# Prologue rework: sum of squares, issue order of the first weight tiles and key pages, bias prefetch, top-k interleave

A Trainium2 kernel in raw Bass, reviewed for correctness before it was run.

## The reference

~~~python
import math
import jax, jax.numpy as jnp
from jax import lax
import numpy as np
D_MODEL = 2048
BATCH = 1
SEQ = 512
DEPTH = 1
DEC_BATCH = 8
DEC_SEQ = 8
PAST_LEN = 512
PAGE_SIZE = 128
N_ATT_HEADS = 8
ATT_HEAD_DIM = 128
ATT_WIDTH = N_ATT_HEADS * ATT_HEAD_DIM
N_IDX_HEADS = 16
IDX_DIM = 64
TOPK_MAX = 256
N_SSM_HEADS = 16
SSM_HEAD_DIM = 64
SSM_WIDTH = N_SSM_HEADS * SSM_HEAD_DIM
N_SSM_GROUPS = 2
SSM_STATE = 128
CONV_W = 4
CONV_DIM = SSM_WIDTH + 2 * N_SSM_GROUPS * SSM_STATE
SSD_CHUNK = 128
MIX_WIDTH = ATT_WIDTH + SSM_WIDTH
IN_WIDTH = 3 * ATT_WIDTH + N_IDX_HEADS * IDX_DIM + IDX_DIM + N_IDX_HEADS + SSM_WIDTH + CONV_DIM + N_SSM_HEADS
FFN_HIDDEN = -(-8 * D_MODEL // (3 * 256)) * 256
N_BUCKETS = 32
MAX_DISTANCE = 128
NORM_EPS = 1e-6
PROMPT_QBLOCK = 64
SAMPLE_QBLOCK = 1
kernel_name = "hymba_dsa_ssd_decoder_step"
def _split_points():
    sizes = [ATT_WIDTH, ATT_WIDTH, ATT_WIDTH, N_IDX_HEADS * IDX_DIM, IDX_DIM, N_IDX_HEADS,
             SSM_WIDTH, CONV_DIM, N_SSM_HEADS]
    return [int(s) for s in np.cumsum(sizes)[:-1]]
def rmsnorm(x, g):
    xf = x.astype(jnp.float32)
    y = xf * lax.rsqrt(jnp.mean(xf * xf, axis=-1, keepdims=True) + NORM_EPS)
    return (y * g.astype(jnp.float32)).astype(x.dtype)
def t5_bucket(rel):
    max_exact = N_BUCKETS // 2
    relf = jnp.maximum(rel, 1).astype(jnp.float32)
    large = max_exact + (jnp.log(relf / max_exact) / math.log(MAX_DISTANCE / max_exact)
                         * (N_BUCKETS - max_exact)).astype(jnp.int32)
    large = jnp.minimum(large, N_BUCKETS - 1)
    return jnp.where(rel < max_exact, rel, large)
def indexer_topk(qi, w, kidx, qpos, topk):
    s = jax.nn.relu(jnp.einsum('bqhd,bld->bqhl', qi, kidx))
    score = jnp.einsum('bqhl,bqh->bql', s, w).astype(jnp.float32)
    allowed = jnp.arange(kidx.shape[1], dtype=jnp.int32)[None, :] <= qpos[:, None]
    score = jnp.where(allowed[None], score, -jnp.inf)
    _, idx = lax.top_k(score, topk)
    return idx
def sparse_attend(q, k_sel, v_sel, idx, qpos, rel_bias):
    logits = jnp.einsum('bqhd,bqkhd->bqhk', q, k_sel).astype(jnp.float32) * (ATT_HEAD_DIM ** -0.5)
    rel = qpos[None, :, None] - idx
    bias = rel_bias[t5_bucket(jnp.maximum(rel, 0))]
    logits = logits + jnp.moveaxis(bias, -1, 2).astype(jnp.float32)
    logits = jnp.where((rel >= 0)[:, :, None, :], logits, -jnp.inf)
    p = jax.nn.softmax(logits, axis=-1)
    return jnp.einsum('bqhk,bqkhd->bqhd', p.astype(v_sel.dtype), v_sel)
def _gather_rows(a, i):
    return jax.vmap(lambda ab, ib: ab[ib])(a, i)
def dsa_prompt(q, k, v, qi, w, kidx, rel_bias):
    B, S = q.shape[:2]
    topk = min(TOPK_MAX, S // 4)
    nb = S // PROMPT_QBLOCK
    def blk(xs):
        qb, qib, wb, qpos = xs
        idx = indexer_topk(qib, wb, kidx, qpos, topk)
        return sparse_attend(qb, _gather_rows(k, idx), _gather_rows(v, idx), idx, qpos, rel_bias)
    to_blocks = lambda a: jnp.moveaxis(a.reshape(B, nb, PROMPT_QBLOCK, *a.shape[2:]), 1, 0)
    qpos = jnp.arange(S, dtype=jnp.int32).reshape(nb, PROMPT_QBLOCK)
    out = lax.map(blk, (to_blocks(q), to_blocks(qi), to_blocks(w), qpos))
    return jnp.moveaxis(out, 0, 1).reshape(B, S, ATT_WIDTH)
def dsa_sample(q, k_new, v_new, qi, w, kidx_new, cache_k, cache_v, cache_kidx, page_table, rel_bias):
    B, T = q.shape[:2]
    n_pages = page_table.shape[1]
    past = n_pages * PAGE_SIZE
    kidx_past = cache_kidx[page_table].reshape(B, past, IDX_DIM)
    kidx_all = jnp.concatenate([kidx_past, kidx_new], axis=1)
    topk = min(TOPK_MAX, (past + T) // 4)
    def gather(cache, new, idx):
        in_past = idx < past
        pidx = jnp.minimum(idx, past - 1)
        phys = jnp.take_along_axis(page_table, (pidx // PAGE_SIZE).reshape(B, -1), axis=1).reshape(idx.shape)
        rows_past = cache[phys, pidx % PAGE_SIZE]
        rows_new = _gather_rows(new, jnp.clip(idx - past, 0, T - 1))
        return jnp.where(in_past[..., None, None], rows_past, rows_new)
    nb = T // SAMPLE_QBLOCK
    def blk(xs):
        qb, qib, wb, qpos = xs
        idx = indexer_topk(qib, wb, kidx_all, qpos, topk)
        return sparse_attend(qb, gather(cache_k, k_new, idx), gather(cache_v, v_new, idx), idx, qpos, rel_bias)
    to_blocks = lambda a: jnp.moveaxis(a.reshape(B, nb, SAMPLE_QBLOCK, *a.shape[2:]), 1, 0)
    qpos = (past + jnp.arange(T, dtype=jnp.int32)).reshape(nb, SAMPLE_QBLOCK)
    out = lax.map(blk, (to_blocks(q), to_blocks(qi), to_blocks(w), qpos))
    return jnp.moveaxis(out, 0, 1).reshape(B, T, ATT_WIDTH)
def causal_conv(xbc, conv_w, conv_b, prefix):
    T = xbc.shape[1]
    xp = jnp.concatenate([prefix.astype(xbc.dtype), xbc], axis=1)
    out = conv_b + sum(xp[:, j:j + T] * conv_w[j] for j in range(CONV_W))
    return jax.nn.silu(out), xp[:, -(CONV_W - 1):]
def ssd_scan(x, dt, A, Bm, Cm, h0, chunk):
    Bsz, T = x.shape[:2]
    nc = T // chunk
    rep = N_SSM_HEADS // N_SSM_GROUPS
    f32 = jnp.float32
    Bh = jnp.repeat(Bm.astype(f32), rep, axis=2)
    Ch = jnp.repeat(Cm.astype(f32), rep, axis=2)
    a = dt * A
    to_chunks = lambda t: jnp.moveaxis(t.reshape(Bsz, nc, chunk, *t.shape[2:]), 1, 0)
    causal = jnp.tril(jnp.ones((chunk, chunk), dtype=bool))
    def step(h, xs):
        xc, dtc, ac, Bc, Cc = xs
        acum = jnp.cumsum(ac, axis=1)
        seg = acum[:, :, None, :] - acum[:, None, :, :]
        decay = jnp.exp(jnp.where(causal[None, :, :, None], seg, -jnp.inf))
        cb = jnp.einsum('bihn,bjhn->bijh', Cc, Bc)
        y_intra = jnp.einsum('bijh,bjh,bjhp->bihp', cb * decay, dtc, xc)
        y_inter = jnp.einsum('bihn,bhpn->bihp', Cc, h) * jnp.exp(acum)[..., None]
        last = acum[:, -1]
        wts = jnp.exp(last[:, None, :] - acum) * dtc
        h_new = h * jnp.exp(last)[..., None, None] + jnp.einsum('bjh,bjhn,bjhp->bhpn', wts, Bc, xc)
        return h_new, y_intra + y_inter
    h_fin, ys = lax.scan(step, h0.astype(f32),
                         (to_chunks(x.astype(f32)), to_chunks(dt), to_chunks(a), to_chunks(Bh), to_chunks(Ch)))
    y = jnp.moveaxis(ys, 0, 1).reshape(Bsz, T, N_SSM_HEADS, SSM_HEAD_DIM)
    return y, h_fin
def layer(x, att_fn, conv_prefix, h0, chunk, norm_attn, w_in, idx_k_norm, conv_w, conv_b,
          dt_bias, a_log, d_skip, ssm_norm, w_out, norm_ffn, w_gate, w_up, w_down):
    B, T, _ = x.shape
    u = rmsnorm(x, norm_attn)
    proj = u @ w_in
    q, k, v, qi, ki, wi, z, xbc, dtr = jnp.split(proj, _split_points(), axis=-1)
    q = q.reshape(B, T, N_ATT_HEADS, ATT_HEAD_DIM)
    k = k.reshape(B, T, N_ATT_HEADS, ATT_HEAD_DIM)
    v = v.reshape(B, T, N_ATT_HEADS, ATT_HEAD_DIM)
    qi = qi.reshape(B, T, N_IDX_HEADS, IDX_DIM)
    ki = rmsnorm(ki, idx_k_norm)
    att = att_fn(q, k, v, qi, wi, ki)
    xc, conv_tail = causal_conv(xbc, conv_w, conv_b, conv_prefix)
    xs = xc[..., :SSM_WIDTH].reshape(B, T, N_SSM_HEADS, SSM_HEAD_DIM)
    Bm = xc[..., SSM_WIDTH:SSM_WIDTH + N_SSM_GROUPS * SSM_STATE].reshape(B, T, N_SSM_GROUPS, SSM_STATE)
    Cm = xc[..., SSM_WIDTH + N_SSM_GROUPS * SSM_STATE:].reshape(B, T, N_SSM_GROUPS, SSM_STATE)
    dt = jax.nn.softplus(dtr.astype(jnp.float32) + dt_bias.astype(jnp.float32))
    A = -jnp.exp(a_log.astype(jnp.float32))
    y, h_fin = ssd_scan(xs, dt, A, Bm, Cm, h0, chunk)
    y = (y + d_skip.astype(jnp.float32)[:, None] * xs.astype(jnp.float32)).astype(x.dtype)
    y = rmsnorm(y.reshape(B, T, SSM_WIDTH) * jax.nn.silu(z), ssm_norm)
    h = x + jnp.concatenate([att, y], axis=-1) @ w_out
    f = rmsnorm(h, norm_ffn)
    h = h + (jax.nn.silu(f @ w_gate) * (f @ w_up)) @ w_down
    return h, k, v, ki, conv_tail, h_fin.astype(h0.dtype)
def setup_inputs(seed: int = 0) -> dict:
    key = jax.random.key(seed)
    ks = jax.random.split(key, 24)
    f32 = jnp.float32
    n_pages = PAST_LEN // PAGE_SIZE
    used = DEC_BATCH * n_pages
    n_phys = used + max(1, used // 4)
    nrm = lambda k, shape, s: s * jax.random.normal(k, shape, f32)
    dt0 = jnp.exp(jax.random.uniform(ks[14], (DEPTH, N_SSM_HEADS), f32, math.log(1e-3), math.log(1e-1)))
    return {
        "x_prompt": nrm(ks[0], (BATCH, SEQ, D_MODEL), 1.0),
        "x_sample": nrm(ks[1], (DEC_BATCH, DEC_SEQ, D_MODEL), 1.0),
        "cache_k": nrm(ks[2], (DEPTH, n_phys, PAGE_SIZE, N_ATT_HEADS, ATT_HEAD_DIM), 1.0),
        "cache_v": nrm(ks[3], (DEPTH, n_phys, PAGE_SIZE, N_ATT_HEADS, ATT_HEAD_DIM), 1.0),
        "cache_kidx": nrm(ks[4], (DEPTH, n_phys, PAGE_SIZE, IDX_DIM), 1.0),
        "state_conv": nrm(ks[5], (DEPTH, DEC_BATCH, CONV_W - 1, CONV_DIM), 1.0),
        "state_ssm": nrm(ks[6], (DEPTH, DEC_BATCH, N_SSM_HEADS, SSM_HEAD_DIM, SSM_STATE), 0.1),
        "page_table": jax.random.permutation(ks[7], n_phys)[:used].reshape(DEC_BATCH, n_pages).astype(jnp.int32),
        "rel_bias": nrm(ks[8], (N_BUCKETS, N_ATT_HEADS), 0.5),
        "norm_attn": 1.0 + nrm(ks[9], (DEPTH, D_MODEL), 0.02),
        "w_in": nrm(ks[10], (DEPTH, D_MODEL, IN_WIDTH), D_MODEL ** -0.5),
        "idx_k_norm": 1.0 + nrm(ks[11], (DEPTH, IDX_DIM), 0.02),
        "conv_w": nrm(ks[12], (DEPTH, CONV_W, CONV_DIM), CONV_W ** -0.5),
        "conv_b": nrm(ks[13], (DEPTH, CONV_DIM), 0.02),
        "dt_bias": dt0 + jnp.log(-jnp.expm1(-dt0)),
        "a_log": jnp.log(jax.random.uniform(ks[15], (DEPTH, N_SSM_HEADS), f32, 1.0, 16.0)),
        "d_skip": 1.0 + nrm(ks[16], (DEPTH, N_SSM_HEADS), 0.1),
        "ssm_norm": 1.0 + nrm(ks[17], (DEPTH, SSM_WIDTH), 0.02),
        "w_out": nrm(ks[18], (DEPTH, MIX_WIDTH, D_MODEL), MIX_WIDTH ** -0.5),
        "norm_ffn": 1.0 + nrm(ks[19], (DEPTH, D_MODEL), 0.02),
        "w_gate": nrm(ks[20], (DEPTH, D_MODEL, FFN_HIDDEN), D_MODEL ** -0.5),
        "w_up": nrm(ks[21], (DEPTH, D_MODEL, FFN_HIDDEN), D_MODEL ** -0.5),
        "w_down": nrm(ks[22], (DEPTH, FFN_HIDDEN, D_MODEL), FFN_HIDDEN ** -0.5),
        "norm_final": 1.0 + nrm(ks[23], (D_MODEL,), 0.02),
    }
def reference(x_prompt, x_sample, cache_k, cache_v, cache_kidx, state_conv, state_ssm, page_table,
              rel_bias, norm_attn, w_in, idx_k_norm, conv_w, conv_b, dt_bias, a_log, d_skip, ssm_norm,
              w_out, norm_ffn, w_gate, w_up, w_down, norm_final):
    hp, hs = x_prompt, x_sample
    kp, vp, kip, cp, sp = [], [], [], [], []
    ksm, vsm, kism, csm, ssm_s = [], [], [], [], []
    zero_conv = jnp.zeros((x_prompt.shape[0], CONV_W - 1, CONV_DIM), x_prompt.dtype)
    zero_ssm = jnp.zeros((x_prompt.shape[0], N_SSM_HEADS, SSM_HEAD_DIM, SSM_STATE), state_ssm.dtype)
    for l in range(DEPTH):
        wl = (norm_attn[l], w_in[l], idx_k_norm[l], conv_w[l], conv_b[l], dt_bias[l], a_log[l],
              d_skip[l], ssm_norm[l], w_out[l], norm_ffn[l], w_gate[l], w_up[l], w_down[l])
        att_p = lambda q, k, v, qi, wi, ki: dsa_prompt(q, k, v, qi, wi, ki, rel_bias)
        hp, k1, v1, ki1, c1, s1 = layer(hp, att_p, zero_conv, zero_ssm, SSD_CHUNK, *wl)
        ck, cv, cki = cache_k[l], cache_v[l], cache_kidx[l]
        att_s = lambda q, k, v, qi, wi, ki: dsa_sample(q, k, v, qi, wi, ki, ck, cv, cki, page_table, rel_bias)
        hs, k2, v2, ki2, c2, s2 = layer(hs, att_s, state_conv[l], state_ssm[l], hs.shape[1], *wl)
        kp.append(k1); vp.append(v1); kip.append(ki1); cp.append(c1); sp.append(s1)
        ksm.append(k2); vsm.append(v2); kism.append(ki2); csm.append(c2); ssm_s.append(s2)
    y_prompt = rmsnorm(hp, norm_final)
    y_sample = rmsnorm(hs, norm_final)
    return (y_prompt, y_sample,
            jnp.stack(kp), jnp.stack(vp), jnp.stack(kip), jnp.stack(cp), jnp.stack(sp),
            jnp.stack(ksm), jnp.stack(vsm), jnp.stack(kism), jnp.stack(csm), jnp.stack(ssm_s))
_drawn_inputs = setup_inputs
def setup_inputs(seed=0):
    import zlib
    import numpy as np
    out = dict(_drawn_inputs(seed))
    spreads = {}
    factors = {'idx_k_norm': 7.59,
     'ssm_norm': 4.72,
     'norm_ffn': 4.594,
     'norm_final': 8.25,
     'rel_bias': 3.072}
    for name, (base, spread) in spreads.items():
        noise = np.random.default_rng([zlib.crc32(name.encode()), seed]).standard_normal(out[name].shape)
        drawn = base * np.exp(spread * noise) if base else spread * noise
        out[name] = __import__('jax').numpy.asarray(drawn.astype(out[name].dtype))
    for name, factor in factors.items():
        out[name] = (out[name] * factor).astype(out[name].dtype)
    return out
~~~

## The kernel before

This version passed the check below.

Parts that the change does not touch are left out, as marked.

~~~python
import math
import numpy as np
import concourse.bass as bass
from concourse import mybir
from contextlib import ExitStack
F32 = mybir.dt.float32
F32R = mybir.dt.float32r
I32 = mybir.dt.int32
ALU = mybir.AluOpType
ACT = mybir.ActivationFunctionType
AX = mybir.AxisListType
P = 128
DM = 2048
KT = DM // P
NP, NB, NQ = 512, 8, 8
NS = NB * NQ
NT = NP + NS
HALF = NT // 2
NH, DH = 8, 128
NI, DI = 16, 64
NM, DS = 16, 64
CONV = 1536
QKV, QI0, KI0, Z0, XB0, DT0 = 1024, 3072, 4096, 4176, 5200, 6736
HID = 5632
NG = HID // 512
PAST, PAGE = 512, 128
TOPK_P, TOPK_S = 128, 130
MASKED = -3.0e38
BIG = 1.0e30
REL = 384
SCALE = DH ** -0.5
EPS = 1e-6
def build(nc, I, O):
    ctx = ExitStack()
    with ctx:
        base = (nc.sbuf_base + 31) // 32 * 32
        top = [base]
        def sb(name, shape, dt=F32, at=None):
            size = (int(np.prod(shape[1:])) * 4 + 31) // 32 * 32
            if at is None:
                at = top[0]
                top[0] += size
            assert at + size <= nc.sbuf_usable_end, (name, at + size - nc.sbuf_usable_end)
            spot[name] = at, at + size
            return nc.alloc_sbuf_tensor_at(name, shape, dt, offset=at)
        spot = {}
        def sem(name):
            return ctx.enter_context(nc.semaphore(name))
        def scratch(name, shape):
            return nc.dram_tensor(name, shape, F32).ap()
        AH = sb("AH", [P, KT, NT], F32R)
        AL = sb("AL", [P, KT, NT], F32R)
        WRAW = sb("WRAW", [P, 4, KT * P])
        WH = sb("WH", [P, 2, 8, P], F32R)
        WL = sb("WL", [P, 2, 8, P], F32R)
        ident = sb("ident", [P, P])
        ones = sb("ones", [P, P])
        eps = sb("eps", [P, 1])
        g_attn = sb("g_attn", [P, KT])
        rstd = sb("rstd", [P, 2, HALF])
        tokd = sb("tokd", [P, 5, 3, NM])
        neg_p = sb("neg_p", [P, 1280])
        neg_s = sb("neg_s", [NS, NT])
        page = sb("page", [1, 32], I32)
        gains = sb("gains", [P, 40])
        side = top[0]
        PT_OFF = [0, 128, 384, 768]
        XR = sb("XR", [P, KT, NT], at=side)
        xin = sb("xin", [P, 4, DM], at=spot["XR"][1])
        sq = sb("sq", [P, 3, NT], at=spot["neg_p"][0])
        top[0] = side
        qi2 = sb("qi2", [P, NI // 2, NT])
        qis = sb("qis", [DI, NB, NI, NQ])
        kwd = sb("kwd", [112, NT])
        kwt = sb("kwt", [P, 5, 112])
        kin = sb("kin", [P, 5, 2, DI])
        kit = sb("kit", [P, NT])
        kc = sb("kc", [P, 4, 4, DI])
        kcT = sb("kcT", [DI, 2, PAST])
        wsel = sb("wsel", [P, NB, NS])
        selm = sb("selm", [P, NB, NS])
        sc = sb("sc", [P, 1152])
        scs = sb("scs", [NS, NT])
        da = sb("da", [NM, 3, NT], at=spot["sc"][0])
        rl = sb("rl", [P, 4, 512])
        dtmp = sb("dtmp", [NM, 4, NT], at=spot["rl"][0])
        top[0] = max(top[0], spot["dtmp"][1])
        cb = sb("cb", [P, 2, 3 + NP])
        cs = sb("cs", [P, 2, NB, 3 + NQ])
        ev = sb("ev", [P, 2, 2, HALF])
        qtmp = sb("qtmp", [DI, NI // 2, NS], at=spot["cb"][0])
        stc = sb("stc", [24, CONV], at=spot["cb"][0])
        tails = sb("tails", [P, 12, 27])
        sct = sb("sct", [P, 12, 24])
# ... lines 95 to 168 left out
        G = [ctx.enter_context(nc.psum_tensor(f"G{i}", [P, 2, 512], F32)) for i in range(2)]
        B = [ctx.enter_context(nc.psum_tensor(f"B{i}", [P, 512], F32)) for i in range(4)]
# ... lines 171 to 233 left out
        MAMBA = {"xtok0", "xtok1", "btok0", "btok1", "cb0", "cb1", "su", "hTb0", "hTb1", "y0", "y1", "y2", "y3", "ys", "us0", "us1", "fin"}
# ... lines 235 to 268 left out
        def tclaim(eng, name, i):
            eng.wait_ge(free[where[name]], nth(name, i))
        def twait(eng, name, i):
            eng.wait_ge(full[where[name]], nth(name, i) + 1)
        def tgiven(eng, name, i):
            eng.wait_ge(free[where[name]], nth(name, i) + 1)
        def tmade(ins, name):
            ins.then_inc(full[where[name]], 1)
        def ttaken(ins, name):
            ins.then_inc(free[where[name]], 1)
        def bank(name):
            return B[use[name][0] if name in use else where[name]]
        def claim(eng, name):
            b, n = use[name]
            if n:
                eng.wait_ge(free[b], n)
        def made(ins, name):
            ins.then_inc(full[use[name][0]], 1)
        def wait(eng, name):
            b, n = use[name]
            eng.wait_ge(full[b], n + 1)
        def given(eng, name):
            b, n = use[name]
            eng.wait_ge(free[b], n + 1)
        def taken(ins, name):
            ins.then_inc(free[use[name][0]], 1)
        C3, T3 = 58 + 48, 29 + 24
        TF = T3 + KT
        D_AT = {1: 0, 2: 1}
        LOADS = 16 * 11
        NCONST = 2 + 9 + 4 + 2 + 3
        PAIR_COL = [QI0 + 256 * p for p in range(4)] + [Z0 + 256 * p for p in range(4)] + [XB0 + 256 * p for p in range(6)]
# ... lines 301 to 304 left out
        def _(sp):
            def const(dst, src, slow=False):
                sp.dma_start(dst, src, allow_slow_non_contiguous=slow).then_inc(s["c_in"], 16)
            for t in range(4):
                sp.dma_start(xin[:, t, :], I["x_prompt"][t * P:(t + 1) * P, :]).then_inc(x_in[t], 16)
            const(ident[:, :], I["ident"])
            const(g_attn[:, :], I["norm_attn"].rearrange("(k p) -> p k", p=P), True)
            sp.dma_start(WRAW[:, 0, :].rearrange("p (k c) -> p k c", c=P)[:, :, 0:96], w_v[:, :, KI0:KI0 + 96]).then_inc(w_in[0], 16)
            sp.dma_start(WRAW[:, 0, :].rearrange("p (k c) -> p k c", c=P)[:, :, 96:112], w_v[:, :, DT0:DT0 + 16]).then_inc(w_in[0], 16)
            def load_pair(p):
                if p >= 2:
                    sp.wait_ge(s["w_lo"], 4 * p - 6)
                dst = WRAW[:, 2 * (p % 2):2 * (p % 2) + 2, :].rearrange("p s (k c) -> p (s k c)", c=P).rearrange("p (k c) -> p k c", c=256)
                c = PAIR_COL[p - 1]
                sp.dma_start(dst, w_v[:, :, c:c + 256]).then_inc(w_in[p % 2], 16)
            load_pair(1)
            sp.wait_ge(full[1], 2)
            sp.dma_start(xin[0:NS, 0, :], I["x_sample"]).then_inc(x_in[4], 16)
            sp.wait_ge(free[0], 10)
            sp.wait_ge(free[1], 10)
            sp.dma_start(xres.rearrange("k p n -> p k n"), XR[:, :, :]).then_inc(s["x_store"], 16)
            load_pair(2)
# ... lines 327 to 345 left out
            const(gains[:, 32:40], I["ssm_norm"].rearrange("(k p) -> p k", p=P), True)
            const(page[:, :], I["page_table"].rearrange("(a b) -> a b", a=1))
            sp.dma_start(stc[:, :], I["state_conv"]).then_inc(s["stc_in"], 16)
            sp.wait_ge(s["c_in"], 16 * NCONST)
            def phys(b, j):
                n = 4 * b + j
                return sp.value_load(page[0:1, n:n + 1], min_val=0, max_val=I["cache_kidx"].shape[0] // PAGE - 1) * PAGE
            def load_kc(b):
                if b >= 4:
                    sp.wait_ge(full[2], use[("kcT", b - 4)][1] + 1)
                for j in range(4):
                    sp.dma_start(kc[:, b % 4, j, :], I["cache_kidx"][bass.ds(phys(b, j), PAGE), :]).then_inc(kc_in[b % 4], 16)
            for b in range(4):
                load_kc(b)
            sp.wait_ge(s["tile_taken"], 1)
            sp.dma_start(dtmp[:, 0, :], kwd[96:112, :]).then_inc(s["dt_in"], 16)
            sp.dma_start(wiS, kwd[64:80, NP:NT]).then_inc(s["wi_out"], 16)
            sp.wait_ge(s["wi_out"], 16)
            for b in range(NB):
                sp.dma_start(wcol[:, b:b + 1], bass.AP(wiS.tensor, b * NQ, [[NS, NI], [1, NQ], [1, 1]]), allow_slow_non_contiguous=True).then_inc(s["wcol_in"], 16)
            sp.wait_ge(s["ki_n"], 1)
            sp.dma_start(O["kidx_prompt"].rearrange("(t p) d -> p t d", p=P), kin[:, 0:4, 0, :]).then_inc(s["ki_out"], 16)
            sp.dma_start(O["kidx_sample"], kin[0:NS, 4, 0, :]).then_inc(s["ki_out"], 16)
            given(sp, "bd")
            sp.dma_start(bdS, bdt[:, :]).then_inc(s["bd_out"], 16)
            sp.wait_ge(s["bd_out"], 16)
            sp.dma_start(bdX, bass.AP(bdS.tensor, 0, [[REL, NH], [0, P], [1, REL]])).then_inc(s["bdx_out"], 16)
            sp.wait_ge(s["da_done"], 1)
            sp.dma_start(acS, da[:, 1, :]).then_inc(s["ac_out"], 16)
            for p in range(3, 15):
                if p == 6:
                    sp.wait_ge(s["tile_taken"], 9)
                    given(sp, ("sct", 2))
                    sp.dma_start(qtmp[:, :, :], qi2[DI:P, :, NP:NT]).then_inc(s["qis_in"], 16)
                load_pair(p)
                for b in {7: (4,), 8: (5, 6), 9: (7,)}.get(p, ()):
                    load_kc(b)
            def load_half(i, n):
                sp.wait_ge(s["w_lo"], 6 * i + (54 if isinstance(i, int) and i == 0 and n < 3 else 56 + n))
                sp.dma_start(raw3[:, n % 3, :, :], w_v[:, 8 * (n % 2):8 * (n % 2) + 8, bass.ds(i * P + QKV * (n // 2), P)]).then_inc(r_in[n % 3], 16)
            for n in range(4):
                load_half(0, n)
# ... lines 388 to 403 left out
            def load_mamba(i):
# ... lines 405 to 414 left out
                one(sp.dma_start(h0[:, :, :], bass.AP(I["state_ssm"].tensor, i * (P * P), [[P, P], [NM * DS * P, NB], [1, P]])))
            def load_bias(a):
                if not (isinstance(a, int) and a == 0):
                    sp.wait_ge(s["lg_done"], 5 * a)
                sp.dma_start(bias_p[:, :], bass.AP(bdX.tensor, a * (P * REL) + P - 1, [[REL - 1, P], [1, 2 * P]])).then_inc(s["bias_in"], 16)
                sp.dma_start(bias_s[:, :], bass.AP(bdX.tensor, a * (P * REL) + P - 1, [[0, NB], [REL - 1, NQ], [1, P + NQ]])).then_inc(s["bias_in"], 16)
            def load_k(a, b, rows, i=None):
                if i is not None:
                    twait(sp, f"kca{(b - 2) % NB}", i)
                for j in range(4):
                    sp.dma_start(kca[:, b % 2, j, :], I["cache_k"][bass.ds(rows[j], PAGE), bass.ds(a * DH, DH)]).then_inc(kca_in[b % 2], 16)
            def load_v(a, b, rows):
                for j in range(4):
                    sp.dma_start(vca[:, b, j, :], I["cache_v"][bass.ds(rows[j], PAGE), bass.ds(a * DH, DH)]).then_inc(s["vca_in"], 16)
            def turn_sp(i, att=True, units=True, mamba=True, more=True):
                a = i - 1
                for n in range(6):
                    if units and (more or n < 3) and not (n < 3 and isinstance(i, int) and i == 0):
                        load_half(i if n < 3 else i + 1, (n + 3) % 6)
                    if n == 0 and att:
                        load_bias(a)
                    if n < 2 and att:
                        if n == 0 and not (isinstance(a, int) and a == 0):
                            twait(sp, "pvs", a)
                        for b in (2 * n, 2 * n + 1):
                            load_v(a, b, first_pages[b])
                    if n == 3 and att:
                        for b in (2, 3):
                            load_k(a, b, first_pages[b], i)
                    if n >= 4 and att:
                        two = (2 * n - 4, 2 * n - 3)
                        rows = [[phys(b, j) for j in range(4)] for b in two]
                        for b, r in zip(two, rows):
# ... lines 448 to 542 left out
            sp.wait_ge(s["y_out"], 80)
        def upper(act, c, raw, half, w=P):
            if not (isinstance(c, int) and c < 2):
                act.wait_ge(s["w_used"], c - 1)
            nc.scalar.copy(WH[:, half, :, 0:w], raw[:, 8 * half:8 * half + 8, :]).then_inc(s["w_hi"], 1)
        def lower(pool, c, raw, half, w=P):
            pool.wait_ge(s["w_hi"], c + 1)
            nc.gpsimd.tensor_tensor(WL[:, half, :, 0:w], raw[:, 8 * half:8 * half + 8, :], WH[:, half, :, 0:w].bitcast(F32), ALU.subtract).then_inc(s["w_lo"], 1)
        def w_down_half(pslot, h):
            return WRAW[:, 2 * pslot:2 * pslot + 2, :].rearrange("p s c -> p (s c)").rearrange("p (k c) -> p k c", c=1024)[:, :, 256 * h:256 * h + 256]
        def as_down(w, half):
            return w[:, half, :, :].rearrange("p (k t) c -> p k (t c)", t=2)
        def upper_p(act, c, h, f, down):
# ... lines 556 to 558 left out
            else:
                nc.scalar.copy(WH[:, h % 2, :, :], raw_pair((1, 0)[f % 2], h // 2)[:, 8 * (h % 2):8 * (h % 2) + 8, :]).then_inc(s["w_hi"], 1)
        def lower_p(pool, c, h, f, down):
            pool.wait_ge(s["w_hi"], c + 1)
            if down:
                nc.gpsimd.tensor_tensor(as_down(WL, h % 2), w_down_half((1, 0)[f % 2], h), as_down(WH, h % 2).bitcast(F32), ALU.subtract).then_inc(s["w_lo"], 1)
            else:
                nc.gpsimd.tensor_tensor(WL[:, h % 2, :, :], raw_pair((1, 0)[f % 2], h // 2)[:, 8 * (h % 2):8 * (h % 2) + 8, :], WH[:, h % 2, :, :].bitcast(F32), ALU.subtract).then_inc(s["w_lo"], 1)
        def upper8(act, c, raw, half):
            act.wait_ge(s["w_used"], c - 1)
            nc.scalar.copy(WH[:, half, :, :], raw).then_inc(s["w_hi"], 1)
        def lower8(pool, c, raw, half):
            pool.wait_ge(s["w_hi"], c + 1)
            nc.gpsimd.tensor_tensor(WL[:, half, :, :], raw, WH[:, half, :, :].bitcast(F32), ALU.subtract).then_inc(s["w_lo"], 1)
        def raw_unit(slot):
            return WRAW[:, slot, :].rearrange("p (k c) -> p k c", c=P)
        def raw_pair(pslot, j):
            return WRAW[:, 2 * pslot:2 * pslot + 2, :].rearrange("p s (k c) -> p (s k c)", c=P).rearrange("p (k c) -> p k c", c=256)[:, :, j * P:(j + 1) * P]
        @block.gpsimd
        def _(pool):
            for h in range(2):
                lower(pool, h, raw_unit(0)[:, :, 0:112], h, 112)
            with pool.Fori(0, 7) as q:
                for o in range(2):
                    for j in range(2):
                        for h in range(2):
                            lower(pool, 8 * q + 4 * o + 2 + 2 * j + h, raw_pair((o + 1) % 2, j), h)
            with pool.Fori(0, 8) as i:
                for n in range(6):
                    lower8(pool, 6 * i + 58 + n, raw3[:, n % 3, :, :], n % 2)
            with pool.Fori(0, 6) as i:
                for f in range(2):
                    for h in range(4):
                        lower_p(pool, 8 * i + (C3 + 4 * f + h), h, f, False)
            with pool.Fori(1, NG) as g:
                for f in range(6):
                    for h in range(4):
                        lower_p(pool, 24 * g + (C3 + 24 + 4 * f + h), h, f, f in (1, 2))
            for f in range(2):
                for h in range(4):
                    lower_p(pool, C3 + 24 * NG + 24 + 4 * f + h, h, f, True)
        def half_unit(pe, c, half, gslot, width=P, shift=0, ready=None):
            pe.wait_ge(s["w_lo"], c + 1)
            for k in range(8 * half, 8 * half + 8):
                if ready:
                    ready(k)
                for wt, act in ((WH, AH), (WH, AL), (WL, AH)):
                    for h in range(2):
                        last = nc.tensor.matmul(G[gslot][0:width, h, 0:HALF], wt[:, half, k % 8, 0:width], act[:, (k + shift) % KT, h * HALF:(h + 1) * HALF],
                                                start=(k == 0 and wt is WH and act is AH), stop=(k == KT - 1 and wt is WL))
            last.then_inc(s["w_used"], 1)
        @block.tensor
        def _(pe):
            mm, tr = nc.tensor.matmul, nc.tensor.transpose
            pe.wait_ge(s["c_in"], 32)
            for t in range(5):
                rows = P if t < 4 else NS
                pe.wait_ge(x_in[t], 16)
                for c in range(4):
                    name = ("x", 4 * t + c)
                    claim(pe, name)
                    for j in range(4):
                        last = tr(bank(name)[:, j * rows:(j + 1) * rows], xin[0:rows, t % 4, (4 * c + j) * P:(4 * c + j + 1) * P], ident[0:rows, 0:rows])
                    made(last, name)
            pe.wait_ge(s["init"], 3)
            for k in range(KT):
                pe.wait_ge(s["sq_A"] if k % 2 else s["sq_D"], k // 2 + 1)
                for h in range(2):
                    last = mm(B[2 + h][:, 0:HALF], ones[:, :], sq[:, k % 3, h * HALF:(h + 1) * HALF], start=(k == 0), stop=(k == KT - 1))
                    if k == KT - 1:
                        made(last, f"ss{h}")
                if k < KT - 1:
                    last.then_inc(s["ss_done"], 1)
            for h in range(2):
                half_unit(pe, h, h, 0, 112, ready=lambda k: pe.wait_ge(s["a_lo"], k + 1))
            def unit(u, prev_taken, side1=None, side2=None):
                pe.wait_ge(s["tile_taken"], u - 1)
                half_unit(pe, 2 * u, 0, u % 2)
                if side1:
                    side1()
                half_unit(pe, 2 * u + 1, 1, u % 2)
                if side2:
                    side2()
            def keys_by_token():
                pe.wait_ge(s["tile_taken"], 1)
                claim(pe, "kw0")
                for t in range(4):
                    last = tr(bank("kw0")[:, t * 112:(t + 1) * 112], kwd[:, t * P:(t + 1) * P], ident[0:112, 0:112])
                made(last, "kw0")
                claim(pe, "kw1")
                made(tr(bank("kw1")[0:NS, 0:112], kwd[:, NP:NT], ident[0:112, 0:112]), "kw1")
            def decay_by_token():
                pe.wait_ge(s["da_done"], 1)
                for j in range(3):
                    name = ("tok", j)
                    claim(pe, name)
                    for t in range(5):
                        rows = P if t < 4 else NS
                        last = tr(bank(name)[0:rows, t * NM:(t + 1) * NM], da[:, j, t * P:t * P + rows], ident[0:NM, 0:NM])
                    made(last, name)
            def keys_by_feature():
                pe.wait_ge(s["ki_n"], 1)
                claim(pe, "ki0")
                for t in range(4):
                    last = tr(bank("ki0")[:, t * P:(t + 1) * P], kin[:, t, :, :].rearrange("p e d -> p (e d)"), ident[:, :])
                made(last, "ki0")
                claim(pe, "ki1")
                made(tr(bank("ki1")[:, 0:NS], kin[0:NS, 4, :, :].rearrange("p e d -> p (e d)"), ident[0:NS, 0:NS]), "ki1")
# ... lines 667 to 1001 left out
            def last_sum():
# ... lines 1003 to 1005 left out
                for t in (0, 4, 3, 2, 1):
                    rows = P if t < 4 else NS
                    last = mm(bank("fss")[0:rows, 0:5], acc[:, t * P:t * P + rows], pick[:, 4 - t:9 - t], start=(t == 0), stop=(t == 1))
                made(last, "fss")
            def back(m):
                pe.wait_ge(s["o_scaled"], 4 * m + 4)
                for t in range(5):
# ... lines 1013 to 1015 left out
                    for j in range(4):
                        last = tr(bank(name)[0:rows, j * P:(j + 1) * P], XR[:, 4 * m + j, t * P:t * P + rows], ident[:, :])
                    made(last, name)
            pe.wait_ge(s["hl_done"], 4 * NG)
            for h in range(8):
                T = T1 + 24 * (NG - 1) + 2 * h
# ... lines 1022 to 1026 left out
        @block.scalar
        def _(act):
            copy, actv = nc.scalar.copy, nc.scalar.activation
            for n in range(0, 20, 2):
                t, c = n // 4, n % 4
                rows = P if t < 4 else NS
                wait(act, ("x", n))
                ins = copy(XR[:, 4 * c:4 * c + 4, t * P:t * P + rows], bank(("x", n))[:, 0:4 * rows].rearrange("p (a b) -> p a b", a=4))
                taken(ins, ("x", n))
            act.wait_ge(free[0], 10)
            act.wait_ge(free[1], 10)
            act.wait_ge(s["c_in"], 32)
            for k in range(KT):
                actv(AH[:, k, :], XR[:, k, :], ACT.Copy, scale=g_attn[:, k:k + 1]).then_inc(s["a_hi"], 1)
                if k % 2:
                    if k >= 3:
                        act.wait_ge(s["ss_done"], k - 2)
                    actv(sq[:, k % 3, :], XR[:, k, :], ACT.Square).then_inc(s["sq_A"], 1)
            act.wait_ge(w_in[0], 32)
            for h in range(2):
                upper(act, h, raw_unit(0)[:, :, 0:112], h, 112)
            def hi(c):
                p, j, h = (c + 2) // 4, (c - 2) % 4 // 2, c % 2
                if (c - 2) % 4 == 0:
                    act.wait_ge(w_in[p % 2], 16 * (p // 2 + 2) if p % 2 == 0 else 16 * (p // 2 + 1))
                upper(act, c, raw_pair(p % 2, j), h)
            act.wait_ge(s["init"], 3)
            for h in range(2):
                wait(act, f"ss{h}")
                ins = actv(rstd[:, h, :], bank(f"ss{h}")[:, 0:HALF], ACT.Sqrt, bias=eps[:, :], scale=1.0 / DM)
                taken(ins, f"ss{h}")
            for c in range(2, 8):
                hi(c)
            act.wait_ge(s["c_in"], 16 * NCONST)
            actv(dvec[:, 2:3], dvec[:, 1:2], ACT.Exp).then_inc(s["dt_a"], 1)
            wait(act, "bd")
            ins = copy(bdt[:, :], bank("bd")[0:NH, 0:REL])
            taken(ins, "bd")
            for g in range(3):
                wait(act, ("sct", g))
                ins = copy(sct[:, 4 * g:4 * g + 4, :], bank(("sct", g))[:, 0:96].rearrange("p (a b) -> p a b", a=4))
                taken(ins, ("sct", g))
            act.wait_ge(s["init"], 4)
            for g in range(2):
                wait(act, f"kw{g}")
                ins = (copy(kwt[:, 0:4, :], bank("kw0")[:, 0:448].rearrange("p (a b) -> p a b", a=4)) if g == 0
                       else copy(kwt[0:NS, 4, :], bank("kw1")[0:NS, 0:112]))
                taken(ins, f"kw{g}")
            hi(8)
            act.wait_ge(s["dt_b"], 1)
            actv(dtmp[:, 2, :], dtmp[:, 1, :], ACT.Exp).then_inc(s["dt_a"], 1)
            act.wait_ge(s["dt_b"], 2)
            actv(dtmp[:, 3, :], dtmp[:, 3, :], ACT.Ln).then_inc(s["dt_a"], 1)
            hi(9)
            act.wait_ge(s["dt_b"], 3)
            actv(da[:, 2, :], da[:, 2, :], ACT.Exp).then_inc(s["dt_a"], 1)
            act.wait_ge(s["ki_ms"], 1)
            actv(small[:, 8:13], small[:, 0:5], ACT.Sqrt, bias=eps[:, :], scale=1.0 / DI).then_inc(s["ki_rt"], 1)
            hi(10)
            hi(11)
            for g in range(2):
                wait(act, f"ki{g}")
# ... lines 1089 to 1099 left out
            for z in range(8):
# ... lines 1101 to 1112 left out
                if z >= 2:
                    wait(act, ("ss", z - 2))
                ins = copy(kcT[:, z % 2, :], bank(("kcT", z))[0:DI, :])
                taken(ins, ("kcT", z))
                wait(act, ("ss", z))
                if z >= 2:
                    act.wait_ge(s["rls_used"], z - 1)
# ... lines 1120 to 1308 left out
            def last_squares(n):
                T = T3 + KT + 8 + 24 * (NG - 1) + n
# ... lines 1311 to 1356 left out
            with act.Fori(1, NG) as g:
                c0, T0 = 24 * g + (C3 + 24), 24 * g + (TF + 8 - 24)
                T = T0
                tail = lambda: hidden(g - 1, 3, None, True)
                for f in range(6):
# ... lines 1362 to 1372 left out
                    T = T + (8 if down else 2)
# ... lines 1374 to 1391 left out
        def _(dve):
            ts_, tt, stt, cp = nc.vector.tensor_scalar, nc.vector.tensor_tensor, nc.vector.scalar_tensor_tensor, nc.vector.tensor_copy
            chained = [0]
            def link(ins):
                chained[0] += 1
                ins.then_inc(s["chain"], 1)
                dve.wait_ge(s["chain"], chained[0])
            nc.vector.memset(ones[:, :], 1.0).then_inc(s["init"], 1)
            nc.vector.memset(eps[:, :], EPS).then_inc(s["init"], 1)
            nc.vector.memset(tokd[:, :, :, :], 0.0).then_inc(s["init"], 1)
            for n in range(1, 20, 2):
                t, c = n // 4, n % 4
                rows = P if t < 4 else NS
                wait(dve, ("x", n))
                taken(cp(XR[:, 4 * c:4 * c + 4, t * P:t * P + rows], bank(("x", n))[:, 0:4 * rows].rearrange("p (a b) -> p a b", a=4)), ("x", n))
            dve.wait_ge(free[0], 10)
            dve.wait_ge(free[1], 10)
            dve.wait_ge(s["c_in"], 32)
            for k in range(KT):
                if k % 2 == 0:
                    if k >= 3:
                        dve.wait_ge(s["ss_done"], k - 2)
                    tt(sq[:, k % 3, :], XR[:, k, :], XR[:, k, :], ALU.mult).then_inc(s["sq_D"], 1)
                dve.wait_ge(s["a_hi"], k + 1)
                stt(AL[:, k, :], XR[:, k, :], g_attn[:, k:k + 1], AH[:, k, :].bitcast(F32), ALU.mult, ALU.subtract).then_inc(s["a_lo"], 1)
            for h in range(2):
                given(dve, f"ss{h}")
            link(nc.vector.reciprocal(rstd[:, :, :], rstd[:, :, :]))
            dve.wait_ge(s["x_store"], 16)
            nc.vector.memset(kwt[:, :, :], 0.0).then_inc(s["init"], 1)
            dve.wait_ge(s["w_used"], 2)
            ins = tt(kwd[:, :].rearrange("p (a b) -> p a b", a=2), G[0][0:112, :, 0:HALF], rstd[0:112, :, :], ALU.mult)
            ins.then_inc(s["tile_taken"], 1)
            def take_qi(h):
                dve.wait_ge(s["w_used"], 2 * h + 4)
                ins = tt(qi2[:, h, :].rearrange("p (a b) -> p a b", a=2), G[(h + 1) % 2][:, :, 0:HALF], rstd[:, :, :], ALU.mult)
                ins.then_inc(s["tile_taken"], 1)
            take_qi(0)
            dve.wait_ge(s["dt_in"], 16)
            dve.wait_ge(s["c_in"], 16 * NCONST)
            dve.wait_ge(s["dt_a"], 1)
            link(ts_(dvec[:, 3:4], dvec[:, 2:3], -1.0, None, ALU.mult))
            link(ts_(dtmp[:, 0, :], dtmp[:, 0, :], dvec[:, 0:1], None, ALU.add))
            stt(dtmp[:, 1, :], dtmp[:, 0, :], -1.0, dtmp[:, 0, :], ALU.mult, ALU.min).then_inc(s["dt_b"], 1)
            dve.wait_ge(s["dt_a"], 2)
            ts_(dtmp[:, 3, :], dtmp[:, 2, :], 1.0, None, ALU.add).then_inc(s["dt_b"], 1)
            dve.wait_ge(s["dt_b"], 2)
            link(ts_(da[:, 1, :], dtmp[:, 2, :], 1.0, None, ALU.add))
            link(nc.vector.reciprocal(da[:, 0, :], da[:, 1, :]))
            link(stt(da[:, 1, :], da[:, 1, :], 1.0, dtmp[:, 2, :], ALU.subtract, ALU.subtract))
            link(tt(da[:, 1, :], da[:, 1, :], da[:, 0, :], ALU.mult))
            dve.wait_ge(s["dt_a"], 3)
            link(tt(dtmp[:, 3, :], dtmp[:, 3, :], da[:, 1, :], ALU.subtract))
            link(stt(da[:, 0, :], dtmp[:, 0, :], 0.0, dtmp[:, 3, :], ALU.max, ALU.add))
            link(ts_(dtmp[:, 0, :], da[:, 0, :], dvec[:, 3:4], None, ALU.mult))
            link(nc.vector.memset(dtmp[:, 1, :], 1.0))
            link(nc.vector.memset(dtmp[:, 1, 0:NP].rearrange("p (c j) -> p c j", j=P)[:, :, 0:1], 0.0))
            link(nc.vector.memset(dtmp[:, 1, NP:NT].rearrange("p (c j) -> p c j", j=NQ)[:, :, 0:1], 0.0))
            link(nc.vector.tensor_tensor_scan(da[:, 1, :], dtmp[:, 1, :], dtmp[:, 0, :], 0.0, ALU.mult, ALU.add))
            for lo, hi, n in ((0, NP, P), (NP, NT, NQ)):
                v = da[:, 1, lo:hi].rearrange("p (c j) -> p c j", j=n)
                link(tt(da[:, 2, lo:hi].rearrange("p (c j) -> p c j", j=n), v[:, :, n - 1:n].to_broadcast([NM, (hi - lo) // n, n]), v, ALU.subtract))
            nc.vector.memset(small[:, 0:8], 0.0).then_inc(s["dt_b"], 1)
            take_qi(1)
            dve.wait_ge(s["dt_a"], 4)
            tt(da[:, 2, :], da[:, 2, :], da[:, 0, :], ALU.mult).then_inc(s["da_done"], 1)
            given(dve, "kw0")
            given(dve, "kw1")
            dve.wait_ge(s["dt_b"], 3)
            link(tt(kin[:, :, 0, :], kwt[:, :, 0:DI], kwt[:, :, 0:DI], ALU.mult))
            nc.vector.reduce_sum(small[:, 0:5], kin[:, :, 0, :], AX.X).then_inc(s["ki_ms"], 1)
            link(cp(wtok[:, :, :], kwt[:, :, 64:80]))
            dve.wait_ge(s["ki_rt"], 1)
            link(nc.vector.reciprocal(small[:, 0:5], small[:, 8:13]))
            link(tt(kin[:, :, 1, :], kwt[:, :, 0:DI], small[:, 0:5].rearrange("p (a b) -> p a b", b=1).to_broadcast([P, 5, DI]), ALU.mult))
            link(tt(kin[:, :, 0, :], kin[:, :, 1, :], gk[:, :].rearrange("p (a b) -> p a b", a=1).to_broadcast([P, 5, DI]), ALU.mult))
            cp(kin[:, :, 1, :], kin[:, :, 0, :]).then_inc(s["ki_n"], 1)
            take_qi(2)
            dve.wait_ge(s["wcol_in"], 16 * NB)
            tt(wsel[:, :, :], selm[:, :, :], wcol[:, :].rearrange("p (a b) -> p a b", b=1).to_broadcast([P, NB, NS]), ALU.mult).then_inc(s["wsel_done"], 1)
            for h in range(3, 8):
                take_qi(h)
            dve.wait_ge(s["tile_taken"], 9)
            for e in range(2):
# ... lines 1476 to 1486 left out
            OFF = {1: 0, 2: 256, 3: 640}
# ... lines 1488 to 1552 left out
            def pick_largest(r, part):
# ... lines 1554 to 1559 left out
                rounds = -(-k // 8)
                lo, hi = part * rounds // 3, (part + 1) * rounds // 3
                for i in range(lo, hi):
                    link(nc.vector.max(m8[0:rows], src if i == 0 else work[0:rows, 0:w]))
                    if i < rounds - 1:
# ... lines 1565 to 1570 left out
                    link(ts_(need, cnt, -1.0, float(k), ALU.mult, ALU.add))
                    link(ts_(e_, src, thr, None, ALU.is_equal))
                    link(nc.vector.tensor_tensor_scan(c_, e_, e_, 0.0, ALU.add, ALU.max))
                    link(stt(c_, c_, need, e_, ALU.is_le, ALU.mult))
                    link(tt(g_, g_, c_, ALU.add))
                    ts_(dst, g_, 1.0, BIG, ALU.subtract, ALU.mult).then_inc(s["topk"], 1)
                    dve.wait_ge(s["topk"], r + 1)
            given(dve, ("sct", 2))
            link(nc.vector.memset(cb[:, :, 0:3], 0.0))
            parts = [(r, part) for r in range(4) for part in range(3)]
            for m in range(12):
                take_xbc(m)
                for _ in range((2, 1, 1, 1, 1, 1, 1, 1, 1, 0, 0, 0)[m]):
                    pick_largest(*parts.pop(0))
            for r, part in parts:
                pick_largest(r, part)
            dve.wait_ge(s["tail_out"], 32)
            for m in range(2):
                dve.wait_ge(ev_st[m], 160)
            for m in range(3):
                given(dve, ("tail", m))
            for v in (xtok, qpad, ssq, hTb):
                nc.vector.memset(v[:, :] if v is ssq else v[:, :, :], 0.0).then_inc(s["h_init"], 1)
            dve.wait_ge(s["h_init"], 4)
            dve.wait_ge(s["h_in"], 48)
# ... lines 1596 to 1607 left out
            def take(i, n, dst):
                dve.wait_ge(s["w_used"], 6 * i + 60 + 2 * n)
                tt(dst[:, :].rearrange("p (a b) -> p a b", a=2), G[(1, 0, 1)[n]][:, :, 0:HALF], rstd[:, :, :], ALU.mult).then_inc(s["tile_taken"], 1)
            def logits(i, t):
                a = i - 1
# ... lines 1613 to 1748 left out
            with dve.Fori(1, 8) as i:
                turn_dve(i)
            nc.vector.memset(ones[:, :], 1.0).then_inc(s["h_init"], 1)
            for h in range(2):
                given(dve, f"ssy{h}")
# ... lines 1754 to 1776 left out
            for n in range(KT):
                dve.wait_ge(xt_in[n % 2], 16 * (n // 2 + 1))
                dve.wait_ge(s["w_used"], C3 + 2 * n + 2)
                tt(two(XR[:, n, :]), G[(T3 + n) % 2][:, :, 0:HALF], two(xt[:, n % 2, :]), ALU.add).then_inc(s["tile_taken"], 1)
                if n:
                    add_squares(n - 1, "sqf_done", "ssf_used")
# ... lines 1783 to 1794 left out
            def take_f(g, j, c, T, slot, up, first=False):
# ... lines 1796 to 1798 left out
                dve.wait_ge(s["w_used"], c + 2)
                tt(two(dst), G[slot % 2][:, :, 0:HALF], rstd[:, :, :], ALU.mult).then_inc(s["tile_taken"], 1)
                if up:
                    dve.wait_ge(s["tile_taken"], T + 1)
# ... lines 1803 to 1806 left out
            def take_down(c, n, T, slot, tiles):
                if n % 2:
                    dve.wait_ge(s["w_used"], c + 1)
                else:
                    dve.wait_ge(s["d_tile"], tiles + n // 2 + 1)
                tt(two(XR[:, n, :]), G[slot % 2][:, :, 0:HALF], two(XR[:, n, :]), ALU.add).then_inc(s["tile_taken"], 1)
            def take_back(m, t):
                name = ("y", m, t)
# ... lines 1815 to 1832 left out
            for n in range(KT):
                T = T1 + 24 * (NG - 1) + n
# ... lines 1835 to 1857 left out
def kernel(**inputs):
# ... lines 1859 to 1887 left out
    I = {k[3:]: nc.dram_tensor(k, v.shape, mybir.dt.from_np(v.dtype), kind="ExternalInput").ap() for k, v in arrays.items()}
# ... lines 1889 to 1891 left out
    O = {k: nc.dram_tensor(k, v, F32, kind="ExternalOutput").ap() for k, v in outs.items()}
# ... lines 1893 to 1900 left out
~~~

## The change

The change takes the sixteen-step ones-matmul accumulation of the first norm off the tensor engine. GpSimd now folds the squared tiles into one `sqsum` tile, and a single matmul per half finishes the reduction, so the first projection can start as soon as its activations are split. The first weight splits, weight pair 3, one query tile and the attention bias loads move earlier, the index-key page loads move behind weight pair 3, and one more top-k part runs between convolution tiles. The aim is a shorter prologue with the same results.

~~~diff
--- before.py
+++ after.py
@@ -67,8 +67,9 @@
         PT_OFF = [0, 128, 384, 768]
         XR = sb("XR", [P, KT, NT], at=side)
         xin = sb("xin", [P, 4, DM], at=spot["XR"][1])
         sq = sb("sq", [P, 3, NT], at=spot["neg_p"][0])
+        sqsum = sb("sqsum", [P, NT], at=spot["xin"][1] - NT * 4)
         top[0] = side
         qi2 = sb("qi2", [P, NI // 2, NT])
         qis = sb("qis", [DI, NB, NI, NQ])
         kwd = sb("kwd", [112, NT])
@@ -354,16 +355,17 @@
                 if b >= 4:
                     sp.wait_ge(full[2], use[("kcT", b - 4)][1] + 1)
                 for j in range(4):
                     sp.dma_start(kc[:, b % 4, j, :], I["cache_kidx"][bass.ds(phys(b, j), PAGE), :]).then_inc(kc_in[b % 4], 16)
-            for b in range(4):
-                load_kc(b)
             sp.wait_ge(s["tile_taken"], 1)
             sp.dma_start(dtmp[:, 0, :], kwd[96:112, :]).then_inc(s["dt_in"], 16)
             sp.dma_start(wiS, kwd[64:80, NP:NT]).then_inc(s["wi_out"], 16)
             sp.wait_ge(s["wi_out"], 16)
             for b in range(NB):
                 sp.dma_start(wcol[:, b:b + 1], bass.AP(wiS.tensor, b * NQ, [[NS, NI], [1, NQ], [1, 1]]), allow_slow_non_contiguous=True).then_inc(s["wcol_in"], 16)
+            load_pair(3)
+            for b in range(4):
+                load_kc(b)
             sp.wait_ge(s["ki_n"], 1)
             sp.dma_start(O["kidx_prompt"].rearrange("(t p) d -> p t d", p=P), kin[:, 0:4, 0, :]).then_inc(s["ki_out"], 16)
             sp.dma_start(O["kidx_sample"], kin[0:NS, 4, 0, :]).then_inc(s["ki_out"], 16)
             given(sp, "bd")
@@ -371,9 +373,9 @@
             sp.wait_ge(s["bd_out"], 16)
             sp.dma_start(bdX, bass.AP(bdS.tensor, 0, [[REL, NH], [0, P], [1, REL]])).then_inc(s["bdx_out"], 16)
             sp.wait_ge(s["da_done"], 1)
             sp.dma_start(acS, da[:, 1, :]).then_inc(s["ac_out"], 16)
-            for p in range(3, 15):
+            for p in range(4, 15):
                 if p == 6:
                     sp.wait_ge(s["tile_taken"], 9)
                     given(sp, ("sct", 2))
                     sp.dma_start(qtmp[:, :, :], qi2[DI:P, :, NP:NT]).then_inc(s["qis_in"], 16)
@@ -427,13 +429,13 @@
                 for j in range(4):
                     sp.dma_start(vca[:, b, j, :], I["cache_v"][bass.ds(rows[j], PAGE), bass.ds(a * DH, DH)]).then_inc(s["vca_in"], 16)
             def turn_sp(i, att=True, units=True, mamba=True, more=True):
                 a = i - 1
+                if att:
+                    load_bias(a)
                 for n in range(6):
                     if units and (more or n < 3) and not (n < 3 and isinstance(i, int) and i == 0):
                         load_half(i if n < 3 else i + 1, (n + 3) % 6)
-                    if n == 0 and att:
-                        load_bias(a)
                     if n < 2 and att:
                         if n == 0 and not (isinstance(a, int) and a == 0):
                             twait(sp, "pvs", a)
                         for b in (2 * n, 2 * n + 1):
@@ -577,8 +579,19 @@
         @block.gpsimd
         def _(pool):
             for h in range(2):
                 lower(pool, h, raw_unit(0)[:, :, 0:112], h, 112)
+            pool.wait_ge(free[0], 10)
+            pool.wait_ge(free[1], 10)
+            for k in range(1, KT):
+                if k == 1:
+                    pool.wait_ge(s["sq_D"], 1)
+                    pool.wait_ge(s["sq_A"], 1)
+                    nc.gpsimd.tensor_tensor(sqsum[:, :], sq[:, 0, :], sq[:, 1, :], ALU.add).then_inc(s["ss_done"], 2)
+                else:
+                    pool.wait_ge(s["sq_A"] if k % 2 else s["sq_D"], k // 2 + 1)
+                    pool.wait_ge(s["ss_done"], k)
+                    nc.gpsimd.tensor_tensor(sqsum[:, :], sqsum[:, :], sq[:, k % 3, :], ALU.add).then_inc(s["ss_done"], 1)
             with pool.Fori(0, 7) as q:
                 for o in range(2):
                     for j in range(2):
                         for h in range(2):
@@ -619,19 +632,14 @@
                     claim(pe, name)
                     for j in range(4):
                         last = tr(bank(name)[:, j * rows:(j + 1) * rows], xin[0:rows, t % 4, (4 * c + j) * P:(4 * c + j + 1) * P], ident[0:rows, 0:rows])
                     made(last, name)
-            pe.wait_ge(s["init"], 3)
-            for k in range(KT):
-                pe.wait_ge(s["sq_A"] if k % 2 else s["sq_D"], k // 2 + 1)
-                for h in range(2):
-                    last = mm(B[2 + h][:, 0:HALF], ones[:, :], sq[:, k % 3, h * HALF:(h + 1) * HALF], start=(k == 0), stop=(k == KT - 1))
-                    if k == KT - 1:
-                        made(last, f"ss{h}")
-                if k < KT - 1:
-                    last.then_inc(s["ss_done"], 1)
             for h in range(2):
                 half_unit(pe, h, h, 0, 112, ready=lambda k: pe.wait_ge(s["a_lo"], k + 1))
+            pe.wait_ge(s["init"], 3)
+            pe.wait_ge(s["ss_done"], KT)
+            for h in range(2):
+                made(mm(bank(f"ss{h}")[:, 0:HALF], ones[:, :], sqsum[:, h * HALF:(h + 1) * HALF], start=True, stop=True), f"ss{h}")
             def unit(u, prev_taken, side1=None, side2=None):
                 pe.wait_ge(s["tile_taken"], u - 1)
                 half_unit(pe, 2 * u, 0, u % 2)
                 if side1:
@@ -1035,28 +1043,29 @@
                 taken(ins, ("x", n))
             act.wait_ge(free[0], 10)
             act.wait_ge(free[1], 10)
             act.wait_ge(s["c_in"], 32)
+            act.wait_ge(w_in[0], 32)
+            for h in range(2):
+                upper(act, h, raw_unit(0)[:, :, 0:112], h, 112)
             for k in range(KT):
                 actv(AH[:, k, :], XR[:, k, :], ACT.Copy, scale=g_attn[:, k:k + 1]).then_inc(s["a_hi"], 1)
                 if k % 2:
                     if k >= 3:
                         act.wait_ge(s["ss_done"], k - 2)
                     actv(sq[:, k % 3, :], XR[:, k, :], ACT.Square).then_inc(s["sq_A"], 1)
-            act.wait_ge(w_in[0], 32)
-            for h in range(2):
-                upper(act, h, raw_unit(0)[:, :, 0:112], h, 112)
             def hi(c):
                 p, j, h = (c + 2) // 4, (c - 2) % 4 // 2, c % 2
                 if (c - 2) % 4 == 0:
                     act.wait_ge(w_in[p % 2], 16 * (p // 2 + 2) if p % 2 == 0 else 16 * (p // 2 + 1))
                 upper(act, c, raw_pair(p % 2, j), h)
+            hi(2)
             act.wait_ge(s["init"], 3)
             for h in range(2):
                 wait(act, f"ss{h}")
                 ins = actv(rstd[:, h, :], bank(f"ss{h}")[:, 0:HALF], ACT.Sqrt, bias=eps[:, :], scale=1.0 / DM)
                 taken(ins, f"ss{h}")
-            for c in range(2, 8):
+            for c in range(3, 8):
                 hi(c)
             act.wait_ge(s["c_in"], 16 * NCONST)
             actv(dvec[:, 2:3], dvec[:, 1:2], ACT.Exp).then_inc(s["dt_a"], 1)
             wait(act, "bd")
@@ -1432,8 +1441,9 @@
             dve.wait_ge(s["dt_a"], 1)
             link(ts_(dvec[:, 3:4], dvec[:, 2:3], -1.0, None, ALU.mult))
             link(ts_(dtmp[:, 0, :], dtmp[:, 0, :], dvec[:, 0:1], None, ALU.add))
             stt(dtmp[:, 1, :], dtmp[:, 0, :], -1.0, dtmp[:, 0, :], ALU.mult, ALU.min).then_inc(s["dt_b"], 1)
+            take_qi(1)
             dve.wait_ge(s["dt_a"], 2)
             ts_(dtmp[:, 3, :], dtmp[:, 2, :], 1.0, None, ALU.add).then_inc(s["dt_b"], 1)
             dve.wait_ge(s["dt_b"], 2)
             link(ts_(da[:, 1, :], dtmp[:, 2, :], 1.0, None, ALU.add))
@@ -1451,9 +1461,8 @@
             for lo, hi, n in ((0, NP, P), (NP, NT, NQ)):
                 v = da[:, 1, lo:hi].rearrange("p (c j) -> p c j", j=n)
                 link(tt(da[:, 2, lo:hi].rearrange("p (c j) -> p c j", j=n), v[:, :, n - 1:n].to_broadcast([NM, (hi - lo) // n, n]), v, ALU.subtract))
             nc.vector.memset(small[:, 0:8], 0.0).then_inc(s["dt_b"], 1)
-            take_qi(1)
             dve.wait_ge(s["dt_a"], 4)
             tt(da[:, 2, :], da[:, 2, :], da[:, 0, :], ALU.mult).then_inc(s["da_done"], 1)
             given(dve, "kw0")
             given(dve, "kw1")
@@ -1579,9 +1588,9 @@
             link(nc.vector.memset(cb[:, :, 0:3], 0.0))
             parts = [(r, part) for r in range(4) for part in range(3)]
             for m in range(12):
                 take_xbc(m)
-                for _ in range((2, 1, 1, 1, 1, 1, 1, 1, 1, 0, 0, 0)[m]):
+                for _ in range((2, 1, 1, 1, 1, 1, 1, 1, 1, 1, 0, 0)[m]):
                     pick_largest(*parts.pop(0))
             for r, part in parts:
                 pick_largest(r, part)
             dve.wait_ge(s["tail_out"], 32)
~~~

## The check

The check is the build for the chip, then a run in the instruction-level simulator with its race detector on. The run must end, and the outputs must be finite and agree with the reference within bounds. The ways it can end:

A. it passes
B. a data race: two accesses to the same memory (SBUF, PSUM or DRAM) that nothing orders, a PSUM bank conflict among them
C. a semaphore race: a wait that different increments can meet, or an increment or clear that is not ordered with a wait and can change what the wait sees
D. deadlock or hang: instructions wait on each other for ever, whether the build finds the cycle, the simulator stops, or the run times out
E. NaN or inf turns up in an output or on the way
F. wrong values: finite, but they differ from the reference by more than the check allows
G. a read of memory that was never written or still holds another tile's data, or an access out of bounds
H. the build refuses the kernel: no space, an operand or instruction that the hardware rules do not allow, or a check of the builder such as low-precision accumulation
I. the chip stops the program with an error

## The review, before the run

**`sqsum` placement.** `xin` spans 36864 to 69632 bytes past `side`, so `sqsum` takes 67328 to 69632, the tail of `xin` slot 3.
- The earlier readers are the PE transposes. Pool waits `free[0]` and `free[1]` at 10, which covers all twenty evacuations. The sample reload uses slot 0.
- In the next layout `stc` ends at 66496, so only `ev` (65184 to 69792) overlaps. Evacuation into `ev` comes after ACT's `wait(act, f"ss{h}")` and DVE's `given(dve, f"ss{h}")`, hence after the PE read.

**`ss_done` counts.**
- The k=1 add gives 2 and each later add gives 1, so step k leaves k+1 and the last leaves 16. PE waits `KT` = 16.
- Pool's own wait `ss_done >= k` equals the value left by the preceding add, so the in-place read is ordered. The Trainium skill's GPSIMD reference says consecutive Pool instructions are not a barrier between Q7 cores; this wait is likely needed too, and it is present.
- Writers of `sq[:, k % 3]` wait for k-2, meaning tile k-3 has been read. At k=3 the value goes from 0 to 2 after both tile 0 and tile 1 are read.
- The one unusual item is `then_inc(s["ss_done"], 2)` on a compute instruction. The skill's overview states increments of 1 for compute semaphores, so a refusal is conceivable.

**Cycle check at the start.**
- ACT now runs `upper` 0 and 1 before the AH loop, and they need only `w_in[0]`. Pool's `lower` 0 and 1 need those, and then Pool folds squares.
- PE's first halves need `w_lo` 1 and 2 and `a_lo` up to 16, none of which needs the sum.
- `hi(2)` waits `w_in[1]` 16 and `w_used` 1, both reachable before the norm matmul. No cycle.
- WL half 0 is rewritten by `lower(2)` only after `w_hi` 3, which follows `w_used` 1.

**`c_in`.** SP can pass `load_pair(2)` earlier, because `w_lo` 2 no longer implies the AH loop ended. Suppose more constants were issued before DVE's wait at 32. PE passed that value before SP could see `full[1]` at 2, so the first two loads stay unambiguous.

**Moved `take_qi(1)`.** It needs `w_used` 6. DVE has already waited `dt_a` 1, which ACT raises after `hi(7)`, itself behind `w_used` 6. It cannot block. The order of `tile_taken` is unchanged.

**SP reorder.** `load_pair(3)` waits `w_lo` 6, exactly the four halves of pair 1 plus two. `kc` occupies the last tiles of XR. Loading it after `tile_taken` 1 is safer than before, since DVE by then has waited on `x_store`, the AL loop and both `ss` evacuations. The range now starting at 4 loads no pair twice.

**Bias.** `load_bias` now precedes `load_half(i, 3)`. Its guard `lg_done >= 5a` concerns the previous turn's logits, whose inputs SP issued a turn earlier. ACT reaches half (i,3) only after PE used (i,1), so no cycle appears. For a = 0 the earlier `w_lo` 65 wait disappears from in front of it. Phase-change waits on SP ahead of turn 0 should cover any overlay, but those lines are not shown.

**Top-k.** The counts now sum to 11 of 12 parts, and the remainder loop takes the last.

**Numerics.** The sum of squares is only reassociated in fp32. The query-token scale is positive and the index keys are normalised again, so ranking should hold. `start=True, stop=True` on banks 2 and 3 is a fresh group.

**Least trusted place.** `sq` lies over `neg_p` and `neg_s`, and the constant load of `neg_p` sits in unshown SP lines. If its guard is the `ss` bank or `init` 4, it still covers Pool's last read. If it is `w_used` 2, it no longer does, because PE now runs those halves before the sum. The old `kc` loads needed AL, the squares and the store all finished, which suggests a strong guard.

Chances: A 0.77, B 0.09, C 0.02, D 0.03, E 0.01, F 0.02, G 0.01, H 0.04, I 0.01.

Forecast: A.

## The result

The version passed the check.

## Which parts matter

Each of these was run through the same check:

- the change without its part at lines 434 to 581 (from `if n == 0 and att:`) of the kernel before: deadlocked ("DeadlockException: Deadlock detected! / simulate(): machine quiescent with 65 timeline(s) still parked — deadlock: /   core 0 I-11201: parked on SemWait { wait: SyncWait { sync_type: semaphore, id: 153, ant_name: Some("ss_done"), wait_mode: sem_ge_imm, wait_value: Some(1), wait_reg: None }, receive_overhead_ns: 8 }")
- the change without its part at lines 623 to 1047 (from `pe.wait_ge(s["init"], 3)`) of the kernel before: failed with a data race ("RaceCondition: Single-core race (core 0) / READ(sqsum_67) without proper synchronization with prior op WRITE(sqsum_67) which is Pool instruction #8, but this READ is only synchronized with Pool instructions through #4. / Prior Instruction I-3072 :  PL TensorTensor out=[dt.float32@sqsum_67_set:[[576, 128], [1, 576]]] in=[dt.float32@sq_66_set:[[1728, 128], [1, 576]], dt.float32@sq_66_set+576:[[1728, 128], [1, 576]]] op=AluOpType.add  update:S[ss_done]+=2")

## Why

**The running sum.** Pool's adds read and write `sqsum` in place. The order comes from `pool.wait_ge(s["ss_done"], k)` together with the increments. The k=1 add gives 2 and each later add gives 1, so step k leaves k+1. The wait at step k therefore needs exactly the preceding add. PE's `pe.wait_ge(s["ss_done"], KT)` needs 16, which is the last add.

This holds only while Pool is the sole source of `ss_done`. The run without the part at lines 623 to 1047 shows it. That part holds PE's old loop and, by line count, the later place of ACT's `upper` calls.
- Left out, PE again gives `last.then_inc(s["ss_done"], 1)`, and ACT again reaches `upper` only after its square loop.
- ACT's last wait there, at k=15, is for 13. Pool's `lower` needs that `upper`, so PE alone has raised the count to at least 13 before Pool folds anything.
- Pool's wait for 2 at step 2 is then already met, and it no longer proves that the k=1 add has finished.
- The detector reported "READ(sqsum_67) without proper synchronization with prior op WRITE(sqsum_67)". The write's operands (`sq` and `sq` + 576) and its "+=2" match the k=1 add. Pool's program order alone did not count as ordering.

**Reuse of the three `sq` slots.** Writer k waits `ss_done` at k-2, and now only Pool supplies it. A value of at least k-2 means tile k-3 has been folded. At k=3 the count goes from 0 to 2 after tiles 0 and 1.

The run without the part at lines 434 to 581 drops the Pool fold while PE's old increments are also gone; by line count it also brings back the `load_bias` call at `n == 0`. It deadlocked on `ss_done` with "wait_value: Some(1)". Among the printed waits only ACT's at k=3 asks for 1, since DVE's first asks for 2. In code order ACT stands at k=3 of its square loop, and no printed instruction raises `ss_done`. This is a missing increment, not a ring of waits.

**The moved `upper` calls.** Pool's order is `lower` 0 and 1, then the fold. ACT's order is now `upper` 0 and 1, then the squares. With `upper` left after the squares and nothing else changed, ACT would stand at k=3 waiting for Pool's fold, while Pool stood earlier, at `lower(0)`, waiting for `w_hi` 1. That is a cycle. That single slip was not run.

**Step of 2.** With an increment of 1 at k=1, Pool's own wait for 2 at k=2 could never be met (not run). The build accepted the step, and the tool text prints it as "update:S[ss_done]+=2".

**Placement.** `sqsum` lies in the last 2304 bytes of `xin` slot 3. Pool's `free[0]` and `free[1]` waits at 10 follow all twenty evacuations, so the transposes that read those bytes are done.

**Moved loads and tile.** `load_kc` now follows `tile_taken` 1. `load_pair(3)` is issued once, since the loop starts at 4. `take_qi(1)` needs `w_used` 6, which ACT's `hi(7)` already required before `dt_a` 1. The top-k counts sum to 11, and the remainder loop takes the twelfth part.

**Not settled singly.** No run isolates the earlier `load_bias`, the `load_kc` move, `hi(2)` or the top-k count. The constant load of `neg_p` over `sq`, and any guard on it, is in lines left out above. The pass shows that these hold together in the simulated run, without naming each guard.

## On a chip

The simulator and its race detector accepted a Pool instruction that raises a semaphore by 2, and the build did too. The Trainium skill's front page, "Trainium Kernel Development and Optimization", gives 1 as the step for compute semaphores, and nothing shown tests a step of 2 on a chip.

## The review in hindsight

The forecast was right, and the deciding step was the `ss_done` count: "step k leaves k+1 and the last leaves 16", with Pool's own wait judged likely needed. The data race with PE's old increments restored confirms that the wait matters and that increments from another engine can meet it early.

One statement is right but leaves something out. The review says PE's first halves need `w_lo` and "`a_lo` up to 16, none of which needs the sum". They do not need the finished sum, but `a_lo` 16 does need the fold to run. DVE's loop waits `ss_done` up to 12 (k=14), and the AH copies it follows sit in ACT's loop, which waits for 11 (k=13) before the last of them. The deadlock run shows a wait for 1 on `ss_done` parked, which by the printed code is the first in ACT's loop. The review checked that the moved `upper` calls were safe without saying that the move is required: Pool's `lower` 0 and 1 stand in front of the fold that ACT's squares wait for.

The doubt about the step of 2 was reasonable to list and is answered, for the build and the simulator, by the tool text. The doubt about constants over `sq` concerned lines left out above.

## What to carry to other kernels

When a reduction moves to another engine, recount every wait on its progress semaphore, and remove the old engine's increments in the same change: here, with both present the wait passed early and the in-place add raced; with neither, the buffer writers hung. An in-place chain on GpSimd needs a wait that covers its own previous instruction, directly or through another engine that waited for it, or an explicit drain, since program order alone did not satisfy the race detector. Then place the new work in its engine's order and check that nothing in front of it waits for an engine that is waiting for it.
